# A change to a kernel

A Trainium2 kernel in raw Bass. Each change is traced through the code before it is run; then its result is given, and at the end why.

## The inputs

From the reference program:

~~~python
D_MODEL = 1024
BATCH = 1
SEQ = 1024
DEPTH = 2
DEC_BATCH = 1
DEC_SEQ = 32
PAST_LEN = 512
CHUNK = 64
HEAD_DIM = 64
MIX_WIDTH = D_MODEL
A_WIDTH = MIX_WIDTH // 2
N_HEADS_A = A_WIDTH // HEAD_DIM
N_KV_A = 2
GROUP_A = N_HEADS_A // N_KV_A
KV_WIDTH_A = N_KV_A * HEAD_DIM
WINDOW = 128
WINDOW_CHUNKS = WINDOW // CHUNK
SWA_CACHE = min(WINDOW, PAST_LEN)
ROPE_THETA = 10000.0
R_WIDTH = MIX_WIDTH - A_WIDTH
N_HEADS_R = R_WIDTH // HEAD_DIM
DECAY_LORA = max(32, int(round(1.8 * D_MODEL ** 0.5 / 32)) * 32)
AAA_LORA = max(32, int(round(1.8 * D_MODEL ** 0.5 / 32)) * 32)
GATE_LORA = max(32, int(round(0.6 * D_MODEL ** 0.8 / 32)) * 32)
RWKV_PROJ = 3 * R_WIDTH + DECAY_LORA + AAA_LORA + GATE_LORA
GN_EPS = 6.4e-4
IN_COLS = A_WIDTH + 2 * KV_WIDTH_A + RWKV_PROJ
MEM_LEN = 256
MEM_HEADS = 4
MEM_HEAD_DIM = 128
MEM_WIDTH = MEM_HEADS * MEM_HEAD_DIM
D_FF = -(-8 * D_MODEL // (3 * 256)) * 256
RMS_EPS = 1e-6
NEG_INF = -1e30
N_NORMS = 7
~~~

The reference program's inputs, by name, type and shape:

~~~text
x_prompt: float32 [1, 1024, 1024]
mem_prompt: float32 [1, 256, 1024]
x_sample: float32 [1, 32, 1024]
cache_swa_k: float32 [2, 1, 128, 2, 64]
cache_swa_v: float32 [2, 1, 128, 2, 64]
cache_mem_k: float32 [2, 1, 256, 4, 128]
cache_mem_v: float32 [2, 1, 256, 4, 128]
state_rwkv: float32 [2, 1, 8, 64, 64]
state_shift: float32 [2, 1, 1, 1824]
norm_gains: float32 [2, 7, 1024]
w_in: float32 [2, 1024, 2592]
attn_sink: float32 [2, 8]
shift_mu: float32 [2, 1824]
rwkv_vecs: float32 [2, 6, 512]
rwkv_rk: float32 [2, 8, 64]
rwkv_w2: float32 [2, 64, 512]
rwkv_a2: float32 [2, 64, 512]
rwkv_g2: float32 [2, 160, 512]
w_out: float32 [2, 1024, 1024]
w_mem_q: float32 [2, 1024, 512]
w_mem_kv: float32 [2, 1024, 1024]
w_mem_o: float32 [2, 512, 1024]
w_gate_up: float32 [2, 1024, 5632]
w_down: float32 [2, 2816, 1024]
~~~

## The kernel

This version passes the check below. Parts that the changes do not touch are left out, as marked.

~~~python
from contextlib import ExitStack
import numpy as np
import concourse.bass as bass
from concourse import mybir
F32 = mybir.dt.float32
F32R = mybir.dt.float32r
ALU = mybir.AluOpType
ACT = mybir.ActivationFunctionType
AX = mybir.AxisListType
P = 128
D_MODEL, SEQ, DEC_SEQ, DEPTH, PAST_LEN = 1024, 1024, 32, 2, 512
T = SEQ + DEC_SEQ
# ... lines 13 to 16 left out
LEVELS = 5
A_WIDTH, KV_A, R_WIDTH = 512, 128, 512
PAIRS = R_WIDTH // P
SPAN = 512
UNITS = SEQ // SPAN
ROW = SEQ + CHUNK
# ... lines 23 to 34 left out
C_ID, C_PERM, C_MEAN, C_BD, C_BDM, C_CEN = (i * P for i in range(6))
# ... lines 36 to 39 left out
C_AE = C_LV + LEVELS * 2 * CHUNK
# ... lines 41 to 43 left out
def constants():
# ... lines 45 to 50 left out
    c[:, C_BD:C_BD + P] = same
# ... lines 52 to 59 left out
    for n in range(LEVELS):
        s, at = 2 << n, C_LV + n * 2 * CHUNK
# ... lines 62 to 66 left out
        at = C_AE + it * 256
# ... lines 68 to 83 left out
def build(nc, io, ctx):
# ... lines 85 to 112 left out
    def S(name):
        if name.endswith("_psum"):
            name = "product_for_vector" if name in for_vector else "product_for_scalar"
        if name not in sems:
            sems[name] = ctx.enter_context(nc.semaphore(name))
        return sems[name]
    def give(e, *names):
        for name in names:
            e.sem_inc(S(name), 1)
    def bank(b, a=0, z=512):
        return PS[:, b * 512 + a:b * 512 + z]
# ... lines 124 to 131 left out
    def cst(at, w=P):
        return CST[:, at:at + w]
    ident, perm, mean = cst(C_ID), cst(C_PERM), cst(C_MEAN)
# ... lines 135 to 154 left out
    KK, RR, BB, KF, VV, GG, BON = range(7)
    def rows_of(j, a):
        return SAM[:, a, :] if j == PAIRS else MIX[:, (j % 2 * 7 + a) * ROW:(j % 2 * 7 + a + 1) * ROW]
    def kr_of(j):
        return SAM[:, 0:2, :] if j == PAIRS else MIX[:, j % 2 * 7 * ROW:(j % 2 * 7 + 2) * ROW].rearrange("p (a t) -> p a t", a=2)
    SETS = MIX[:, 0:14 * ROW].rearrange("p (a t) -> p a t", t=ROW)
    TOK = [MIX[:, 14 * ROW + u * 2560:14 * ROW + (u + 1) * 2560].rearrange("p (x a t) -> p x a t", x=4, a=5) for u in range(UNITS)]
    GBS = MIX[:, 14 * ROW + 5120:14 * ROW + 5632].rearrange("p (a t) -> p a t", a=2)
    STIN = MIX[:, 14 * ROW + 5632:14 * ROW + 5888].rearrange("p (j t) -> p j t", j=PAIRS)
# ... lines 164 to 166 left out
    DD, DD2, NN = (r1flat[:, r0 + i * ROW:r0 + (i + 1) * ROW] for i in range(3))
    EE = r1flat[:, r0 + 3 * ROW:r0 + 3 * ROW + 17 * 65].rearrange("p (c t) -> p c t", t=65)
    by_chunk = lambda x: x.rearrange("p (c t) -> p c t", t=CHUNK)
    TWA, SG1, SG2 = (R2[:, i, :] for i in range(3))
    SEG = r2flat[:, 3 * T:3 * T + ROW]
    LTM = r2flat[:, 3 * T + ROW:3 * T + ROW + 4096].rearrange("p (a t) -> p a t", a=4)
    GT, NEW, ST8 = (LTM[:, i, :].rearrange("p (k t) -> p k t", t=HEAD) for i in range(3))
    XX = [tflat[:, u * 1536:u * 1536 + 512].rearrange("p (g t) -> p g t", t=CHUNK) for u in range(UNITS)]
    T1 = [tflat[:, u * 1536 + 512:u * 1536 + 1024].rearrange("p (g t) -> p g t", t=CHUNK) for u in range(UNITS)]
    XT = [tflat[:, u * 1536 + 1024:u * 1536 + 1536].rearrange("p (g t) -> p g t", t=CHUNK) for u in range(UNITS)]
    PQ = [tflat[:, u * 1536:u * 1536 + 1024].rearrange("p (y t) -> p y t", t=P) for u in range(UNITS)]
    YSQ, YRS = tflat[:, 0:1024], tflat[:, 1536:2560]
    PARTS = ((0, 512), (512, SEQ), (SEQ, T))
    def units(j):
        return ((0, 2),) if j == PAIRS else ((0, 4), (1, 4))
    def chunk_count(j):
        return PAIRS if j == PAIRS else SEQ // CHUNK
    def masked_part(a, u):
        return LTM[:, a, u * 512:(u + 1) * 512].rearrange("p (g t) -> p g t", t=CHUNK)
    def blocks(tiles):
        for x in range(tiles):
            for h in range(2):
                for c in range(2):
# ... lines 190 to 197 stand in the diff
    PROW = AUX[:, 0:128]
    LW = AUX[:, 640:1024]
    SOUT = AUX[:, 0:256].rearrange("p (j t) -> p j t", j=PAIRS)
    SIO = [AUX[:, 384 + b * HEAD:384 + (b + 1) * HEAD] for b in range(2)]
    SHC = AUX[:, 1024:1056]
    xq = r2flat[:, 4 * T:8 * T]
    CKT = xq[:, 0:1024].rearrange("p (h k) -> p h k", h=4)
    CV = [x.rearrange("p (k d) -> p k d", k=2) for x in (xq[:, 1024:2048], tflat[:, 1536:2560])]
    CKR = xq[:, 2048:3072].rearrange("p (k d) -> p k d", k=2)
    CP = xq[:, 3072:4096].rearrange("p (h k) -> p h k", h=4)
    CPT = tflat[:, 0:1024].rearrange("p (h k q) -> p h k q", h=4, k=2)
    CQ = tflat[:, 1024:1536].rearrange("p (h q) -> p h q", h=4)
    MEMT = r2flat[:, 2 * T:2 * T + DB * MEM].rearrange("p (b t) -> p b t", b=DB)
    DOWN_BANKS = [6, 7, 0, 1, 2, 3, 4, 5]
    FIRST_RAW, RAW_BLOCKS = 10, 3 * PAIRS
    RAW_GROUPS = RAW_BLOCKS * CH
# ... lines 214 to 222 left out
    def _(e):
        def weight(slot, src, view=None):
# ... lines 225 to 244 left out
        with e.Fori(0, DEPTH) as l:
# ... lines 246 to 278 left out
            def pair_in(j):
                e.wait_ge(S("lw_free"), 1)
                e.sem_inc(S("lw_free"), -1)
# ... lines 282 to 284 left out
                for dst, src in parts:
                    e.dma_start(dst, src.rearrange("a r n -> (a r) n")[:, j * P:(j + 1) * P]).then_inc(S("lw_full"), 16)
# ... lines 287 to 298 left out
            for j in range(PAIRS):
# ... lines 300 to 307 left out
                e.dma_start(mix_dram[:, 4 + j, 0:SEQ], rows_of(j, RR)[:, 0:SEQ]).then_inc(S("mix_stored"), 16)
# ... lines 309 to 316 left out
            e.dma_start(mix_dram[:, 4:8, SEQ:T], rows_of(PAIRS, RR).rearrange("p (j t) -> p j t", j=PAIRS)[:, :, 0:DEC_SEQ]).then_inc(S("mix_stored"), 16)
            stored()
            give(e, "mix_saved")
            e.wait_ge(S("lw_free"), 1)
            e.sem_inc(S("lw_free"), -1)
# ... lines 322 to 347 left out
    def _(e):
# ... lines 349 to 367 left out
        with e.Fori(0, DEPTH) as l:
# ... lines 369 to 409 left out
            def rotary(n, c0):
# ... lines 411 to 413 left out
                e.tensor_tensor(RT[:, :, 0:n], R1[:, 0:6, tok], COS[:, tok].unsqueeze(1).broadcast_to([P, 6, n]), ALU.mult).then_inc(S("rt_ready"), 1)
# ... lines 415 to 471 left out
    def _(e):
        def claim(*banks):
            for b in banks:
                e.wait_ge(S(f"bank{b}"), 1)
                e.sem_inc(S(f"bank{b}"), -1)
        def transposes(items, b, name, claim=claim):
            claim(b)
            for n, (src, off) in enumerate(items):
# ... lines 480 to 490 left out
        def dense8(slot, b0, name, m=P, cw=CW, chunks=range(CH), first=True):
# ... lines 492 to 496 left out
            for c in chunks:
                claim(b0 + c)
                products(PS[0:m, (b0 + c) * 512:(b0 + c) * 512 + cw], lambda k, p: W[p][:, k, 0:m],
                         lambda k, p: H[p][:, k, c * cw:(c + 1) * cw], DB).then_inc(S(name), 1)
        def dense_pair(names=("dense_psum", "dense_psum")):
# ... lines 502 to 505 left out
            claim(0, 1, 2, 3, 4, 5)
# ... lines 507 to 516 left out
        def block_stats():
            claim(0, 1, 2)
# ... lines 519 to 525 left out
        def stats(n=T):
# ... lines 527 to 529 left out
            for c in range(n // cw):
                claim(c)
# ... lines 532 to 546 left out
        with e.Fori(0, DEPTH) as l:
# ... lines 548 to 568 left out
            def swapped(i, n):
                tok = bass.ds(i, n)
                claim(5, 6)
                e.matmul(PS[:, 2560:2560 + 4 * n].rearrange("p (a t) -> p a t", a=4), perm, R1[:, 0:4, tok], start=True, stop=True)
                e.matmul(PS[:, 3072:3072 + 2 * n].rearrange("p (a t) -> p a t", a=2), perm, R1[:, 4:6, tok], start=True, stop=True).then_inc(S("swap_psum"), 1)
            def scores(n, parts):
                e.wait_ge(S("qk_ready"), 1)
                e.sem_inc(S("qk_ready"), -1)
                for q in range(4):
                    if q % 2 == 0:
                        claim(2 + q // 2, 5 + q // 2)
# ... lines 580 to 591 left out
            def raw_group(d):
# ... lines 593 to 597 left out
                claim(b)
                products(bank(b, 0, CW), lambda k, p: W[p][:, k, :], lambda k, p: (HH, HL)[p][:, k, chunk(c)], DB).then_inc(S("dense_psum"), 1)
            def by_key(g, n, parts):
# ... lines 601 to 603 left out
                for b in range(2):
                    transposes([(SC[0:n, 4 * g + 2 * b + hh, col:col + nk], hh * 256 + kt * P) for hh in range(2)
                                for kt, (ks, col, nk) in enumerate(kparts)], b, "pT_psum")
            def weighted(n, parts):
# ... lines 608 to 610 left out
                claim(0)
                for q in range(4):
                    for kt, (ks, col, nk) in enumerate(kparts):
# ... lines 614 to 618 left out
            def keys_out(n, slot):
                claim(0)
# ... lines 621 to 667 left out
            held = set()
            def returned(b, *more):
                claim(b)
                held.update((b, *more))
            def take(*banks):
                for b in banks:
                    if b in held:
                        held.remove(b)
                    else:
                        claim(b)
            def turn(ins):
                ins.then_inc(S("pe_done"), 1)
                e.wait_ge(S("pe_done"), 1)
                e.sem_inc(S("pe_done"), -1)
            def scores(j, u, tiles, x0):
                for x in (x0, x0 + 1):
# ... lines 684 to 689 stand in the diff
                        for c in range(2):
                            tok = slice(u * SPAN + x * P + c * CHUNK, u * SPAN + x * P + (c + 1) * CHUNK)
                            for h in range(2):
                                p, r = slice(h * HEAD, (h + 1) * HEAD), slice(c * CHUNK, (c + 1) * CHUNK)
                                at = (b0 + h) * 512 + x % 2 * 256
                                out = PS[r, at:at + 256].rearrange("p (a t) -> p a t", a=4)
# ... lines 696 to 704 stand in the diff
                take(3 * u + 1)
                for x, h, g, c, r, p in blocks(tiles):
                    at = (3 * u + 1) * 512 + g * CHUNK
                    ins = e.matmul(PS[r, at:at + CHUNK], XT[u][r, g, :], CST[r, C_I64:C_I64 + CHUNK], start=True, stop=True)
                ins.then_inc(S("chain_for_scalar"), 1)
                take(3 * u)
                for x, h, g, c, r, p in blocks(tiles):
                    at = 3 * u * 512 + x * P + h * HEAD
                    ins = e.matmul(PS[r, at:at + HEAD], masked_part(1, u)[r, g, :], TOK[u][r, x, 2, h * HEAD:(h + 1) * HEAD], start=True, stop=True)
                ins.then_inc(S("chain_for_scalar"), 1)
            def level(j, s):
                for u, tiles in units(j):
                    returned(3 * u + 1)
                    if s == 0:
                        returned(3 * u)
                    take(3 * u)
# ... lines 721 to 724 left out
                for u, tiles in units(j):
# ... lines 726 to 728 left out
                    if s < LEVELS - 1:
# ... lines 730 to 739 left out
            def solved(j):
                for u, tiles in units(j):
                    returned(3 * u + 2)
                    b0 = 4 * u
                    for half in range(tiles // 2):
                        take(b0 + half)
                        for x, h, g, c, r, p in blocks(tiles):
                            if x // 2 == half:
                                at = (b0 + half) * 512 + (x % 2 * 2 + h) * P
# ... lines 749 to 751 left out
            def transitions(j):
                for u, tiles in units(j):
                    for half in range(tiles // 2):
                        returned(4 * u + half)
                    b0 = 2 - 2 * u
                    take(b0, b0 + 1)
                    for x, h, g, c, r, p in blocks(tiles):
                        at, pt = (b0 + c) * 512 + x * CHUNK, PQ[u][r, x * 2 + h, 0:HEAD]
# ... lines 760 to 785 left out
            def read_out(j, k, s):
                for h in range(2):
                    p, at = slice(h * HEAD, (h + 1) * HEAD), k * CHUNK
                    ins = e.matmul(PS[p, at:at + CHUNK], s[p, :], rows_of(j, RR)[p, k * CHUNK:(k + 1) * CHUNK],
# ... lines 790 to 804 left out
            def state_out(states):
                take(5)
                for n, s in enumerate(states):
# ... lines 808 to 839 left out
                e.wait_ge(S("state_ready"), 1)
                e.sem_inc(S("state_ready"), -1)
                held.add(4)
                state_out([ST8[:, PAIRS + k, :] for k in range(PAIRS)])
                returned(5)
            def finished(j):
                n = min(512, chunk_count(j) * CHUNK)
                for u, _ in units(j):
                    returned(u)
                    take(2 + u)
                    e.matmul(bank(2 + u, 0, n), cst(C_CEN), rows_of(j, RR)[:, u * 512:u * 512 + n], start=True, stop=True).then_inc(S("chain_for_scalar"), 1)
                for u, _ in units(j):
                    e.wait_ge(S("ysq_ready"), 1)
                    e.sem_inc(S("ysq_ready"), -1)
                    take(4 + u)
                    e.matmul(bank(4 + u, 0, n), cst(C_BDM), YSQ[:, u * 512:u * 512 + n], start=True, stop=True).then_inc(S("chain_for_scalar"), 1)
# ... lines 856 to 893 stand in the diff
                    e.sem_inc(S("set_ready"), -1)
                else:
                    e.wait_ge(S("sam_ready"), 1)
                    e.sem_inc(S("sam_ready"), -1)
# ... lines 898 to 922 stand in the diff
                give(e, f"bank{b}")
            e.wait_ge(S("shc_full"), 1)
            e.sem_inc(S("shc_full"), -1)
            claim(0)
            for g in range(2):
                ins = e.matmul(PS[g * 64:g * 64 + 16, 0:P], SHC[:, g * 16:(g + 1) * 16], ident, start=True, stop=True)
            ins.then_inc(S("shc_psum"), 1)
            barrier(e, "pe")
            dense_pair()
            with e.Fori(0, 3) as i:
                for s in range(2):
                    dense8(s, 3 * s, "dense_psum")
            stats()
            barrier(e, "pe")
            block_stats()
            dense_pair()
# ... lines 939 to 947 left out
            def cross_scores(n):
                e.wait_ge(S("cq_ready"), 1)
                e.sem_inc(S("cq_ready"), -1)
                claim(0, 1)
# ... lines 952 to 954 left out
            def cross_sums(n, group=0):
# ... lines 956 to 961 left out
                claim(4)
# ... lines 963 to 978 left out
            with e.Fori(0, 2) as i:
                for s in range(2):
# ... lines 981 to 983 left out
                    for o in range(2):
                        for c in range(CH):
                            claim(3 * o + c)
# ... lines 987 to 994 left out
            def down():
                for c in range(CH):
                    e.wait_ge(S("g_ready"), 1)
                    e.sem_inc(S("g_ready"), -1)
                    for k in range(2):
# ... lines 1000 to 1002 left out
                        for m in range(DB):
                            b = DOWN_BANKS[m]
                            if k == 0:
                                claim(b)
# ... lines 1007 to 1011 left out
                            elif m == DB - 1 and c == CH - 1:
# ... lines 1013 to 1032 left out
    def _(e):
# ... lines 1034 to 1039 left out
        def evac(slot, dst, m=P, cw=CW, ch=CH, name="dense_psum", b0=None, then=True):
            b0 = 3 * slot if b0 is None else b0
            for c in range(ch):
                e.wait_ge(S(name), 1)
                e.sem_inc(S(name), -1)
                for out, a, z in dst(c):
                    ins = copy(out, PS[0:m, (b0 + c) * 512 + a:(b0 + c) * 512 + z])
# ... lines 1047 to 1049 left out
                give(e, f"bank{b0 + c}")
            if then:
                split(slot)
        def inverse_root(dst, b0, eps, n=T):
            cw = CW if n == T else n
            for c in range(n // cw):
                e.wait_ge(S("var_psum"), 1)
                e.sem_inc(S("var_psum"), -1)
                e.activation(dst[:, c * cw:(c + 1) * cw], bank(b0 + c, 0, cw), ACT.Ln, bias=CST[:, eps:eps + 1]).then_inc(S("act_done"), 1)
                e.wait_ge(S("act_done"), 1)
                e.sem_inc(S("act_done"), -1)
                give(e, f"bank{b0 + c}")
            e.activation(dst[:, 0:n], dst[:, 0:n], ACT.Exp, scale=-0.5).then_inc(S("rms_ready"), 1)
        def square(src, s, n=T):
# ... lines 1064 to 1066 left out
        def squares(src, n=T):
# ... lines 1068 to 1078 left out
        def highs(src, n=T):
# ... lines 1080 to 1107 left out
        with e.Fori(0, DEPTH) as l:
# ... lines 1109 to 1148 left out
            for n, (s, m) in enumerate(((1, P), (0, P), (1, 32))):
# ... lines 1150 to 1173 left out
            def raw_group(d):
# ... lines 1175 to 1179 left out
                evac(slot, lambda _: [(STAGE[k % 4][:, chunk(c)], 0, CW)], ch=1, b0=b, then=False)
# ... lines 1181 to 1192 left out
            def by_key(g, n, kts):
                for b in range(2):
                    e.wait_ge(S("pT_psum"), 1)
                    e.sem_inc(S("pT_psum"), -1)
                    for kt, nk in enumerate(kts):
# ... lines 1198 to 1271 left out
            def settled(ins):
                ins.then_inc(S("act_done"), 1)
                e.wait_ge(S("act_done"), 1)
                e.sem_inc(S("act_done"), -1)
# ... lines 1276 to 1300 left out
            def state_out(j):
                from_psum("so_out")
                if j < PAIRS:
                    settled(copy(SIO[j % 2], PS[:, 2560:2560 + HEAD]))
                else:
                    settled(copy(SOUT, PS[:, 2560:2560 + PAIRS * HEAD].rearrange("p (j t) -> p j t", j=PAIRS)))
                give(e, "bank5", "state_out")
            def finished(j):
                n = min(512, chunk_count(j) * CHUNK)
                for u, _ in units(j):
                    from_psum("chain_for_scalar")
                    copy(rows_of(j, RR)[:, u * 512:u * 512 + n], bank(u, 0, n)).then_inc(S(f"bank{u}"), 1)
                for u, _ in units(j):
                    from_psum("chain_for_scalar")
                    e.activation(YSQ[:, u * 512:u * 512 + n], bank(2 + u, 0, n), ACT.Square).then_inc(S("ysq_ready"), 1)
                for u, _ in units(j):
                    from_psum("chain_for_scalar")
# ... lines 1318 to 1326 stand in the diff
                        ins = e.activation(dst, src, ACT.Sigmoid, bias=vec(RV_AT, which, j))
                    else:
                        ins = copy(dst, src)
                    ins.then_inc(S(f"bank{b}"), 1)
            def raw_row(j, b, dst):
                e.wait_ge(S(f"rkv_full{b}"), 32)
                e.sem_inc(S(f"rkv_full{b}"), -32)
                copy(RKV[b][:, SEQ + 1:SEQ + 2], vec(SH_AT, b, j))
                copy(SHC[:, 4 * b + j:4 * b + j + 17:16], RKV[b][:, SEQ:T + 2:33])
                e.activation(dst[:, SEQ:T], RKV[b][:, SEQ + 2:T + 2], ACT.Copy, scale=one_less(b, j))
                e.activation(dst[:, 0:SEQ], RKV[b][:, 1:SEQ + 1], ACT.Copy, scale=one_less(b, j)).then_inc(S("row_ready"), 1)
            def prepare(j, piece):
# ... lines 1339 to 1373 stand in the diff
                from_psum("set_act")
                s, t = slice(j * CHUNK, (j + 1) * CHUNK), slice(SEQ, ROW)
                a = j % 2 * 7
                copy(SAM[:, :, s], SETS[:, a:a + 5, t])
                copy(GBS[:, :, s], SETS[:, a + 5:a + 7, t])
                settled(copy(SEC[:, j:j + 5:4], EC[:, j % 2, 36:38]))
                if j == PAIRS - 1:
                    give(e, "sam_ready", "sam_dve")
            def pair(j):
                for u, tiles in units(j):
                    for x0 in range(0, tiles, 2):
                        scores(j, u, x0)
                identities(j)
                ahead = j + 1 if j < PAIRS else j
                prepare(ahead, 0)
                for u, tiles in units(j):
                    first_inverse(j, u, tiles)
                prepare(ahead, 1)
                for s in range(LEVELS):
# ... lines 1393 to 1404 stand in the diff
                pair(j)
            e.wait_ge(S("y_saved"), 2)
            e.sem_inc(S("y_saved"), -2)
            give(e, "shc_full")
            e.wait_ge(S("shc_psum"), 1)
            e.sem_inc(S("shc_psum"), -1)
            for g in range(2):
                ins = copy(AUX[g * 64:g * 64 + 16, 256:384], PS[g * 64:g * 64 + 16, 0:P])
            ins.then_inc(S("act_done"), 1)
            e.wait_ge(S("act_done"), 1)
            e.sem_inc(S("act_done"), -1)
            give(e, "bank0", "shc_ready")
            barrier(e, "act")
            for b in range(DB):
                e.wait_ge(S("mix_act"), 1)
# ... lines 1420 to 1486 left out
            with e.Fori(0, 2) as i:
                for s in range(2):
                    for o in range(2):
                        evac(s, lambda c: [(R2[:, bass.ds((i * 2 + s) * 2 + o, 1), chunk(c)].rearrange("p a t -> p (a t)"), 0, CW)],
                             b0=3 * o, then=(o == 1))
# ... lines 1492 to 1561 left out
    def _(e):
# ... lines 1563 to 1589 left out
        def scaled(dst, src, gain, n=T):
            return e.scalar_tensor_tensor(out=dst, in0=src, scalar=PRM[:, gain:gain + 1], in1=TMP[:, 0, 0:n], op0=ALU.mult, op1=ALU.mult)
        in_tmp = lambda b: TMP[:, 1 + b % 2, :]
        in_r2 = lambda b: R2[:, b, :]
        def normed(src, which, t, n=T):
            g = G_AT + which * DB
# ... lines 1596 to 1605 left out
        def add_normed(which, then=True):
            for b in range(DB):
                scaled(R2[:, b, :], R2[:, b, :], G_AT + which * DB + b).then_inc(S("dve_done"), 1)
# ... lines 1609 to 1650 left out
        with e.Fori(0, DEPTH) as l:
# ... lines 1652 to 1674 left out
            def shifted(dst, mu, sh, m=P):
# ... lines 1676 to 1689 left out
                e.scalar_tensor_tensor(out=dst[:, 0:SEQ], in0=dst[:, 0:SEQ], scalar=mu, in1=PRAW[0:m, 1:SEQ + 1], op0=ALU.mult, op1=ALU.add).then_inc(S("dve_done"), 1)
                e.wait_ge(S("dve_done"), 1)
                e.sem_inc(S("dve_done"), -1)
                e.scalar_tensor_tensor(out=dst[:, SEQ:T], in0=dst[:, SEQ:T], scalar=mu, in1=PRAW[0:m, SEQ + 2:T + 2], op0=ALU.mult, op1=ALU.add).then_inc(S("dve_done"), 1)
# ... lines 1694 to 1701 left out
            for b, (dst, m) in enumerate(((TWA, P), (SG1, P), (SG2[0:32, :], 32))):
# ... lines 1703 to 1715 left out
            def rotary(i, n, slot):
# ... lines 1717 to 1719 left out
                e.tensor_tensor(RU[:, 0:4, 0:n], PS[:, 2560:2560 + 4 * n].rearrange("p (a t) -> p a t", a=4), sn, ALU.mult)
                e.tensor_tensor(RU[:, 4:6, 0:n], PS[:, 3072:3072 + 2 * n].rearrange("p (a t) -> p a t", a=2), sn[:, 0:2, :], ALU.mult).then_inc(S("dve_done"), 1)
# ... lines 1722 to 1731 left out
            def masked(g, n, width, mask):
# ... lines 1733 to 1739 left out
                if mask is None:
                    e.tensor_scalar(dst, src, HEAD ** -0.5, None, ALU.mult).then_inc(S("dve_done"), 1)
# ... lines 1742 to 1744 left out
                else:
                    e.scalar_tensor_tensor(out=dst, in0=src, scalar=HEAD ** -0.5, in1=mask.unsqueeze(1).broadcast_to([n, 4, width]),
                                                op0=ALU.mult, op1=ALU.add).then_inc(S("dve_done"), 1)
# ... lines 1748 to 1753 left out
                e.scalar_tensor_tensor(out=ST[0:n, at + 4:at + 8], in0=ST[0:n, at:at + 4], scalar=-1.0, in1=ST[0:n, 48 + 4 * g:52 + 4 * g],
                                            op0=ALU.mult, op1=ALU.min).then_inc(S("dve_done"), 1)
# ... lines 1756 to 1761 left out
            def normalised(g, n, width):
# ... lines 1763 to 1772 left out
                e.tensor_tensor(s, s, ST[0:n, at + 16:at + 20].unsqueeze(2).broadcast_to([n, 4, width]), ALU.mult).then_inc(S("prob_ready"), 1)
# ... lines 1774 to 1779 left out
            e.tensor_scalar(ST[:, 48:56], ST[:, 40:48], -1.0, None, ALU.mult).then_inc(S("dve_done"), 1)
            e.wait_ge(S("dve_done"), 1)
            e.sem_inc(S("dve_done"), -1)
            def raw_lows(groups):
                for d in groups:
# ... lines 1785 to 1812 left out
            def settled(ins):
                ins.then_inc(S("dve_done"), 1)
                e.wait_ge(S("dve_done"), 1)
                e.sem_inc(S("dve_done"), -1)
            def wait_for(name, n=1):
                e.wait_ge(S(name), n)
                e.sem_inc(S(name), -n)
            bits = lambda at: CST[:, at:at + CHUNK].bitcast(mybir.dt.uint32)
            def scores(j, u, x0):
                b0 = 2 + x0 // 2 % 2 * 2
                wait_for("chain_for_vector", 2)
                src = PS[:, b0 * 512:(b0 + 2) * 512].rearrange("p (g a t) -> p g a t", g=4, a=4)
# ... lines 1825 to 1827 left out
                settled(e.tensor_tensor(dst, src, mask, ALU.mult))
                give(e, f"bank{b0}")
# ... lines 1830 to 1833 left out
            def level(j, s):
                at = C_LV + s * 2 * CHUNK
                for u, tiles in units(j):
                    n = 2 * tiles
                    for k, (x, m) in enumerate(((XX[u], at + CHUNK), (XT[u], at))):
                        if k == 1 or s < LEVELS - 1:
# ... lines 1840 to 1843 left out
            def transitions(j):
                for u, tiles in units(j):
                    wait_for("chain_for_vector")
                    b0, n = 2 - 2 * u, tiles * CHUNK
                    src = PS[:, b0 * 512:(b0 + 2) * 512].rearrange("p (c t) -> p c t", c=2)
# ... lines 1849 to 1851 left out
                    r = rows_of(j, RR)[:, u * SPAN:u * SPAN + 2 * n].rearrange("p (x c t) -> p c x t", c=2, t=CHUNK)
                    e.tensor_tensor(r, r, src[:, :, 256:256 + n].rearrange("p c (x t) -> p c x t", t=CHUNK), ALU.add).then_inc(S(f"bank{b0}"), 1)
# ... lines 1854 to 1856 left out
                e.tensor_tensor(NEW[:, 0:k, :].rearrange("p (x c) t -> p c x t", c=2),
                                PS[:, 1024:2048].rearrange("p (c t) -> p c t", c=2)[:, :, 0:k // 2 * HEAD].rearrange("p c (x t) -> p c x t", t=HEAD),
                                decay, ALU.mult).then_inc(S("bank2"), 1)
            def step(j, k):
                wait_for("chain_for_vector")
                e.scalar_tensor_tensor(out=state(k + 1), in0=PS[:, 2048:2048 + HEAD], scalar=EC[:, j % 2, 20 + k:21 + k], in1=NEW[:, k, :],
                                       op0=ALU.mult, op1=ALU.add).then_inc(S("state_ready"), 1)
            def sample_states():
                spread = lambda at: SEC[:, at:at + 4].unsqueeze(2).broadcast_to([P, PAIRS, HEAD])
                wait_for("chain_for_vector")
                e.tensor_tensor(ST8[:, 0:PAIRS, :], PS[:, 2560:2560 + PAIRS * HEAD].rearrange("p (k t) -> p k t", t=HEAD), spread(4), ALU.mult).then_inc(S("bank5"), 1)
                wait_for("chain_for_vector")
                settled(e.tensor_tensor(ST8[:, PAIRS:2 * PAIRS, :], PS[:, 2048:2048 + PAIRS * HEAD].rearrange("p (k t) -> p k t", t=HEAD), spread(0), ALU.mult))
                e.tensor_tensor(ST8[:, PAIRS:2 * PAIRS, :], ST8[:, PAIRS:2 * PAIRS, :], NEW[:, 0:PAIRS, :], ALU.add).then_inc(S("state_ready"), 1)
            def finished(j):
                y = rows_of(j, RR)
                wait_for("yrs_ready")
                if j < PAIRS:
                    for u in range(2):
                        a, z = u * 512, u * 512 + 512
                        settled(e.scalar_tensor_tensor(out=y[:, a:z], in0=bank(2 + u), scalar=vec(RV_AT, 4, j), in1=YRS[:, a:z], op0=ALU.mult, op1=ALU.mult))
                        give(e, f"bank{2 + u}")
                    y, gg, bon = y[:, 0:SEQ], rows_of(j, GG)[:, 0:SEQ], rows_of(j, BON)[:, 0:SEQ]
                    settled(e.scalar_tensor_tensor(out=y, in0=y, scalar=vec(RV_AT, 5, j), in1=bon, op0=ALU.add, op1=ALU.add))
                else:
                    n = PAIRS * CHUNK
                    gg, bon = GBS[:, 0, :], GBS[:, 1, :]
                    settled(e.tensor_tensor(y, bank(2, 0, n), YRS[:, 0:n], ALU.mult))
                    give(e, "bank2")
                    spread = lambda q: PRM[:, RV_AT + 4 * q:RV_AT + 4 * q + 4].unsqueeze(2).broadcast_to([P, PAIRS, CHUNK])
                    settled(e.tensor_tensor(by_chunk(y), by_chunk(y), spread(4), ALU.mult))
                    settled(e.tensor_tensor(by_chunk(y), by_chunk(y), spread(5), ALU.add))
                    settled(e.tensor_tensor(y, y, bon, ALU.add))
                e.tensor_tensor(y, y, gg, ALU.mult).then_inc(S("y_ready"), 1)
            def raw_row(j, b, dst):
                mu = vec(MU_AT, b, j)
                wait_for("row_ready")
# ... lines 1894 to 1907 stand in the diff
                    e.tensor_copy(ST[:, 0:16], d[:, 0:16, 31])
                    settled(e.tensor_copy(ST[:, 16:17], DD[:, SEQ + 15:SEQ + 16]))
                    e.tensor_tensor(ec[:, 16:17], DD[:, T - 1:T], ST[:, 16:17], ALU.subtract)
                    e.tensor_copy(ec[:, 17:18], ST[:, 16:17])
# ... lines 1912 to 1950 stand in the diff
                for u, tiles in units(j):
                    for x0 in range(0, tiles, 2):
                        scores(j, u, x0)
# ... lines 1954 to 1971 stand in the diff
                finished(j)
            SETS_PAD = SETS[:, :, T:ROW]
            e.memset(SETS_PAD, 0.0)
            e.memset(r1flat[:, r0:r0 + 3 * ROW].rearrange("p (a t) -> p a t", t=ROW)[:, :, T:ROW], 0.0)
            e.memset(r1flat[:, 0:r0].rearrange("p (a t) -> p a t", a=3)[:, :, 0:1], 0.0)
            e.tensor_scalar(PC[:, 0:12], PRM[:, MU_AT:MU_AT + 12], -1.0, 1.0, ALU.mult, ALU.add)
            e.tensor_scalar(PC[:, 12:16], PRM[:, RV_AT + 12:RV_AT + 16], -1.0, 1.0, ALU.mult, ALU.add)
# ... lines 1979 to 1985 stand in the diff
            barrier(e, "dve")
            for b in range(DB):
                e.wait_ge(S("hh_ready"), 1)
                e.sem_inc(S("hh_ready"), -1)
                e.tensor_tensor(HL[:, b, :], R2[:, b, :], HH[:, b, :].bitcast(F32), ALU.subtract).then_inc(S("dve_done"), 1)
                e.wait_ge(S("dve_done"), 1)
                e.sem_inc(S("dve_done"), -1)
                give(e, "h_ready")
            give(e, "r2_free")
            e.memset(TMP[:, 2, :], 0.0).then_inc(S("dve_done"), 1)
            e.wait_ge(S("dve_done"), 1)
            e.sem_inc(S("dve_done"), -1)
            with e.Fori(0, 4) as i:
                for s in range(2):
                    lo(s)
# ... lines 2001 to 2008 left out
            def cross_probs(n):
# ... lines 2010 to 2014 left out
                e.tensor_scalar(ST[0:n, 4:8], ST[0:n, 0:4], -float(P) ** -0.5, None, ALU.mult).then_inc(S("dve_done"), 1)
# ... lines 2016 to 2023 left out
                e.tensor_tensor(CP[0:n, :, :], CP[0:n, :, :], ST[0:n, 0:4].unsqueeze(2).broadcast_to([n, 4, MEM]), ALU.mult).then_inc(S("dve_done"), 1)
# ... lines 2025 to 2065 left out
            def group(first):
                for f in range(2):
                    lo(0)
                    for c in range(CH):
# ... lines 2070 to 2075 left out
                        e.tensor_tensor(TMP[:, 1, chunk(c)], TMP[:, 0, chunk(c)], bank(3 + c, 0, CW), ALU.mult).then_inc(S("dve_done"), 1)
# ... lines 2077 to 2134 left out
~~~

## The check

Each version is built for the chip and then run in the instruction-level simulator with its race detector on. The run must end, and the outputs must be finite and agree with the reference within bounds. A version can fail by a data race, a semaphore race, a deadlock, NaN or inf, wrong values, a read of memory that it has not written, or a refusal by the build. The simulator fills memory that was never written with NaN and refuses most reads of bytes that still belong to an earlier tile.

## Change 1, to the kernel above

~~~diff
--- before.py
+++ after.py
@@ -190,8 +190,10 @@
                     yield x, h, x // 2 * 4 + h * 2 + x % 2, c, slice(c * CHUNK, (c + 1) * CHUNK), slice(h * HEAD, (h + 1) * HEAD)
     def state(k):
         return NEW[:, 0, :] if k == 1 else ST8[:, k - 1, :]
-    def part_bank(n):
-        return 6 + n % 2
+    def part_of(n):
+        which, part = divmod(n, 3)
+        a, z = (PARTS if which < 3 else PARTS[0:2] + ((SEQ, ROW),))[part]
+        return which, a, z, 6 + n % 2
     def vec(at, n, j):
         return PRM[:, at + 4 * n + j:at + 4 * n + j + 1]
     one_less = lambda n, j: PC[:, 4 * n + j:4 * n + j + 1]
@@ -684,6 +686,8 @@
                     transposes([(rows_of(j, a)[:, u * SPAN + x * P:u * SPAN + (x + 1) * P], o * P) for o, a in enumerate((BB, KF, VV, KK))],
                                x % 2, "chain_for_scalar", take)
                 b0 = 2 + x0 // 2 % 2 * 2
+                if u > 0:
+                    returned(b0, b0 + 1)
                 take(b0, b0 + 1)
                 for x in (x0, x0 + 1):
                     for key, parts in ((BB, slice(0, 4, 3)), (KF, slice(1, 3))):
@@ -696,9 +700,6 @@
                                 ins = e.matmul(out[:, parts, :], rows_of(j, key)[p, tok], kr_of(j)[p, :, tok], start=True, stop=True)
                                 if x == x0 + 1 and key == KF and c == 1:
                                     ins.then_inc(S("chain_for_vector"), 1)
-                returned(0)
-                returned(1)
-                returned(b0, b0 + 1)
             def first_inverse(j, u, tiles):
                 e.wait_ge(S("xt0_ready"), 1)
                 e.sem_inc(S("xt0_ready"), -1)
@@ -856,38 +857,26 @@
                 for u, _ in units(j):
                     returned(4 + u)
                     returned(2 + u)
-            def lora(j, which):
-                if j == PAIRS:
-                    return
-                if which == 0:
-                    e.wait_ge(S("lw_full"), 64)
-                    e.sem_inc(S("lw_full"), -64)
-                for n, (a, z) in enumerate(PARTS):
-                    b = part_bank(3 * which + n)
+            def prepare(j, *groups):
+                for n in groups if j < PAIRS else ():
+                    which, a, z, b = part_of(n)
+                    if n == 0:
+                        e.wait_ge(S("lw_full"), 64)
+                        e.sem_inc(S("lw_full"), -64)
+                    elif n in (9, 12):
+                        ready = "ksq_ready" if n == 9 else "rkp_ready"
+                        e.wait_ge(S(ready), 1)
+                        e.sem_inc(S(ready), -1)
                     claim(b)
                     out = bank(b, 0, z - a)
                     if which < 2:
                         p = slice(which * 64, which * 64 + 64)
                         e.matmul(out, LW[p, 0:P], TWA[p, a:z], start=True, stop=True).then_inc(S("z_out"), 1)
-                    else:
+                    elif which == 2:
                         e.matmul(out, LW[:, P:2 * P], SG1[:, a:z], start=True, stop=False)
                         e.matmul(out, LW[0:32, 2 * P:3 * P], SG2[0:32, a:z], start=False, stop=True).then_inc(S("z_out"), 1)
-            def head_sums(j, src, at, ready, name):
-                if j == PAIRS:
-                    return
-                e.wait_ge(S(ready), 1)
-                e.sem_inc(S(ready), -1)
-                for n, (a, z) in enumerate(((0, 512), (512, SEQ), (SEQ, ROW))):
-                    b = part_bank(at + n)
-                    claim(b)
-                    e.matmul(bank(b, 0, z - a), cst(C_BD), src[:, a:z], start=True, stop=True).then_inc(S(name), 1)
-            def prepare(j, piece):
-                if piece < 3:
-                    lora(j, piece)
-                elif piece == 4:
-                    head_sums(j, NN, 9, "ksq_ready", "sums_for_vector")
-                elif piece == 6:
-                    head_sums(j, DD2, 12, "rkp_ready", "sums_for_vector")
+                    else:
+                        e.matmul(out, cst(C_BD), (NN if which == 3 else DD2)[:, a:z], start=True, stop=True).then_inc(S("sums_for_vector"), 1)
             def pair(j):
                 if j < PAIRS:
                     e.wait_ge(S("set_ready"), 1)
@@ -898,25 +887,32 @@
                 for u, tiles in units(j):
                     for x0 in range(0, tiles, 2):
                         scores(j, u, tiles, x0)
+                for b in (0, 1):
+                    returned(b)
+                returned(2, 3)
+                if j < PAIRS:
+                    returned(4, 5)
                 ahead = j + 1 if j < PAIRS else j
-                prepare(ahead, 0)
+                prepare(ahead, 0, 1)
                 for u, tiles in units(j):
                     first_inverse(j, u, tiles)
-                prepare(ahead, 1)
-                for s in range(LEVELS):
+                prepare(ahead, 2, 3)
+                for s, groups in enumerate(((4, 5), (6, 7), (8,), (), (9, 10))):
                     level(j, s)
-                    prepare(ahead, 2 + s)
+                    prepare(ahead, *groups)
                 solved(j)
                 transitions(j)
+                prepare(ahead, 11, 12)
                 if j < PAIRS:
                     for k in range(1, SEQ // CHUNK):
                         step(j, k)
+                        if k == 3:
+                            prepare(ahead, 13, 14)
                     last_state(j)
                 else:
                     sample_states()
                 finished(j)
-            for piece in range(7):
-                prepare(0, piece)
+            prepare(0, *range(15))
             for j in range(PAIRS + 1):
                 pair(j)
             for b in sorted(held):
@@ -1318,9 +1314,9 @@
                     settled(e.activation(YRS[:, u * 512:u * 512 + n], bank(4 + u, 0, n), ACT.Ln, bias=CST[:, C_EPS + 1:C_EPS + 2]))
                     give(e, f"bank{4 + u}")
                 e.activation(YRS[:, 0:n * len(units(j))], YRS[:, 0:n * len(units(j))], ACT.Exp, scale=-0.5).then_inc(S("yrs_ready"), 1)
-            def lora(j, which):
-                for n, (a, z) in enumerate(PARTS):
-                    b = part_bank(3 * which + n)
+            def lora(j, *groups):
+                for n in groups:
+                    which, a, z, b = part_of(n)
                     from_psum("z_out")
                     src, dst = bank(b, 0, z - a), (DD2, rows_of(j, BB), rows_of(j, GG))[which][:, a:z]
                     if which < 2:
@@ -1339,35 +1335,37 @@
                 if j == PAIRS:
                     return
                 ec = EC[:, j % 2, :]
-                if piece == 0:
-                    lora(j, 0)
+                if piece == 1:
+                    lora(j, 0, 1)
+                elif piece == 2:
+                    lora(j, 2, 3)
                     give(e, "dec_ready")
                     if j >= 2:
                         e.wait_ge(S("y_saved"), 1)
                         e.sem_inc(S("y_saved"), -1)
                     raw_row(j, 0, rows_of(j, RR))
-                elif piece == 1:
-                    lora(j, 1)
-                elif piece == 2:
-                    lora(j, 2)
-                    give(e, "lw_free")
+                elif piece == 3:
+                    lora(j, 4, 5)
+                    raw_row(j, 1, rows_of(j, KF))
+                elif piece == 4:
+                    lora(j, 6, 7)
                     from_psum("dd_ready")
                     e.activation(EE[:, :, 1:65], by_chunk(DD), ACT.Exp, scale=-DECAY)
                     e.activation(EE[:, :, 0], ST[:, 0:17], ACT.Exp, scale=DECAY)
                     e.activation(ec[:, 20:38], ec[:, 0:18], ACT.Exp, scale=-DECAY)
                     e.activation(DD, DD, ACT.Exp, scale=DECAY).then_inc(S("exp_done"), 1)
-                elif piece == 3:
-                    raw_row(j, 1, rows_of(j, KF))
+                elif piece == 5:
+                    lora(j, 8)
+                    give(e, "lw_free")
                     from_psum("kf_ready")
                     settled(e.activation(rows_of(j, KK), rows_of(j, KF), ACT.Copy, scale=vec(RV_AT, 2, j)))
                     e.activation(NN, rows_of(j, KK), ACT.Square).then_inc(S("ksq_ready"), 1)
                     e.activation(DD2, rows_of(j, BB), ACT.Identity, scale=vec(RV_AT, 3, j), bias=one_less(3, j)).then_inc(S("rate_ready"), 1)
-                elif piece == 4:
+                    raw_row(j, 2, rows_of(j, VV))
+                elif piece == 8:
                     from_psum("ksum_ready")
                     settled(e.activation(NN, NN, ACT.Ln))
                     e.activation(NN, NN, ACT.Exp, scale=-0.5).then_inc(S("knorm_ready"), 1)
-                elif piece == 5:
-                    raw_row(j, 2, rows_of(j, VV))
             def sample_rows(j):
                 if j == PAIRS:
                     return
@@ -1393,12 +1391,13 @@
                     level(j, s)
                     prepare(ahead, 2 + s)
                 solved(j)
+                prepare(ahead, 8)
                 state_out(j)
                 finished(j)
                 sample_rows(ahead)
             give(e, "lw_free")
             from_psum("mix_clear")
-            for piece in range(7):
+            for piece in range(9):
                 prepare(0, piece)
             sample_rows(0)
             for j in range(PAIRS + 1):
@@ -1894,14 +1893,24 @@
                 e.scalar_tensor_tensor(out=dst[:, SEQ:T], in0=RKV[b][:, SEQ + 1:T + 1], scalar=mu, in1=dst[:, SEQ:T], op0=ALU.mult, op1=ALU.add)
                 settled(e.scalar_tensor_tensor(out=dst[:, 0:SEQ], in0=RKV[b][:, 0:SEQ], scalar=mu, in1=dst[:, 0:SEQ], op0=ALU.mult, op1=ALU.add))
                 give(e, "rkv_free")
+            def sums(j, *groups):
+                for n in groups:
+                    which, a, z, b = part_of(n)
+                    wait_for("sums_for_vector")
+                    if which == 3:
+                        settled(e.tensor_scalar(NN[:, a:z], bank(b, 0, z - a), 1e-24, None, ALU.max))
+                        give(e, f"bank{b}")
+                        if z == ROW:
+                            give(e, "ksum_ready")
+                    else:
+                        e.tensor_tensor(rows_of(j, BON)[:, a:z], rows_of(j, VV)[:, a:z], bank(b, 0, z - a), ALU.mult).then_inc(S(f"bank{b}"), 1)
             def prepare(j, piece):
                 if j == PAIRS:
                     return
                 kk, rr, bb, kf, vv, gg, bon = (rows_of(j, a) for a in range(7))
                 ec = EC[:, j % 2, :]
-                if piece == 0:
+                if piece == 3:
                     raw_row(j, 0, rr)
-                elif piece == 1:
                     wait_for("dec_ready")
                     settled(e.tensor_tensor_scan(DD, SEG, DD2, 0.0, ALU.mult, ALU.add))
                     d = by_chunk(DD)
@@ -1912,39 +1921,31 @@
                     settled(e.tensor_tensor(ec[:, 0:16], d[:, 0:16, 63], ST[:, 0:16], ALU.subtract))
                     e.tensor_tensor(ec[:, 0:15], ec[:, 0:15], ST[:, 1:16], ALU.add)
                     e.tensor_tensor(d, d, ST[:, 0:17].unsqueeze(2).broadcast_to([P, 17, CHUNK]), ALU.subtract).then_inc(S("dd_ready"), 1)
-                elif piece == 3:
+                elif piece == 4:
                     raw_row(j, 1, kf)
                     give(e, "kf_ready")
-                elif piece == 4:
-                    for n, (a, z) in enumerate(((0, 512), (512, SEQ), (SEQ, ROW))):
-                        b = part_bank(9 + n)
-                        wait_for("sums_for_vector")
-                        settled(e.tensor_scalar(NN[:, a:z], bank(b, 0, z - a), 1e-24, None, ALU.max))
-                        give(e, f"bank{b}")
-                    give(e, "ksum_ready")
-                elif piece == 5:
+                elif piece == 7:
+                    sums(j, 9, 10)
+                    wait_for("exp_done")
+                    settled(e.tensor_tensor(bb, bb, DD, ALU.mult))
+                elif piece == 6:
                     wait_for("rate_ready")
                     settled(e.tensor_tensor(kf, kf, DD2, ALU.mult))
                     e.scalar_tensor_tensor(out=DD2, in0=rr, scalar=vec(RK_AT, 0, j), in1=kf, op0=ALU.mult, op1=ALU.mult).then_inc(S("rkp_ready"), 1)
                     raw_row(j, 2, vv)
-                elif piece == 6:
-                    for n, (a, z) in enumerate(((0, 512), (512, SEQ), (SEQ, ROW))):
-                        b = part_bank(12 + n)
-                        wait_for("sums_for_vector")
-                        e.tensor_tensor(bon[:, a:z], vv[:, a:z], bank(b, 0, z - a), ALU.mult).then_inc(S(f"bank{b}"), 1)
-                elif piece == 7:
-                    wait_for("exp_done")
-                    settled(e.tensor_tensor(bb, bb, DD, ALU.mult))
                 elif piece == 8:
+                    sums(j, 11, 12)
+                elif piece == 9:
+                    sums(j, 13, 14)
                     wait_for("knorm_ready")
                     settled(e.tensor_tensor(kk, kk, NN, ALU.mult))
-                elif piece == 9:
+                elif piece == 10:
                     settled(e.tensor_tensor(bb, bb, kk, ALU.mult))
-                elif piece == 10:
+                elif piece == 11:
                     settled(e.tensor_tensor(by_chunk(kk), by_chunk(kk), EE[:, :, 0:64], ALU.mult))
-                elif piece == 11:
+                elif piece == 12:
                     settled(e.tensor_tensor(kf, kf, DD, ALU.mult))
-                elif piece == 12:
+                elif piece == 13:
                     settled(e.tensor_tensor(by_chunk(rr), by_chunk(rr), EE[:, :, 1:65], ALU.mult))
                     give(e, "set_ready", "set_act")
             def pair(j):
@@ -1954,18 +1955,17 @@
                 ahead = j + 1 if j < PAIRS else j
                 for u, tiles in units(j):
                     first_inverse(j, u, tiles)
-                prepare(ahead, 0)
-                prepare(ahead, 1)
                 for s in range(LEVELS):
                     level(j, s)
                     prepare(ahead, 2 + s)
                 prepare(ahead, 7)
                 transitions(j)
+                prepare(ahead, 8)
                 if j < PAIRS:
                     for k in range(1, SEQ // CHUNK):
                         step(j, k)
-                        if k % 3 == 0:
-                            prepare(ahead, 7 + k // 3)
+                        if k >= 5 and k % 2 == 1 and k < 14:
+                            prepare(ahead, 7 + k // 2)
                 else:
                     wait_for("sam_dve")
                     sample_states()
@@ -1979,7 +1979,7 @@
             settled(e.memset(SEG, 1.0))
             settled(e.memset(SEG[:, 0:ROW:CHUNK], 0.0))
             give(e, "rkv_free", "rkv_free", "rkv_free", "mix_clear")
-            for piece in range(13):
+            for piece in range(14):
                 prepare(0, piece)
             for j in range(PAIRS + 1):
                 pair(j)
~~~

### Trace

1. The hunks in order.
- `part_bank` becomes `part_of(n)`, giving group, range and bank 6 or 7.
- TensorE `scores`: `returned(b0, b0+1)` moves to the front for `u > 0`, and the returns at the end go.
- TensorE `prepare` takes group numbers and merges `lora` and `head_sums` (LW, TWA, SG1, SG2, NN, DD2).
- TensorE `pair`: returns of banks 0 to 5 follow all scores, and groups are spread over levels, transitions and step 3.
- ScalarE `lora` takes groups, its pieces are renumbered 1 to 5 and 8, `lw_free` moves, and `prepare(ahead, 8)` follows `solved`.
- VectorE gains `sums`, has pieces 3, 4 and 6 to 13, and gets a new step condition. The opening loops run 9 and 14 pieces.

2. Does `part_of` keep ranges and banks? n=0 gives (0, 0, 512, 6); n=5 gives (1, 1024, 1056, 7); n=8 gives (2, 1024, 1056, 6). For n=9: (3, 0, 512, 7); n=11: (3, 1024, 1088, 7); n=14: (4, 1024, 1088, 6). The old calls `part_bank(3*which+n)`, `part_bank(9+n)` and `part_bank(12+n)` name the same banks. The widest output is 512 fp32 columns, one bank. All three engines use the one function.

3. Bank credits in `scores`, j=0, `held` empty. For u=0, x0=0, `take` claims 0, 1, 2 and 3 from free credits. For x0=2, banks 0 and 1 are claimed after ScalarE's copies, and 4 and 5 from free credits. For u=1, x0=0, `returned(2, 3)` claims only bank 2, which VectorE gives by `give(e, f"bank{b0}")`, and `take(2, 3)` removes both from `held`. For x0=2 the same happens with 4 and 5. At the end `returned(0)`, `returned(1)`, `returned(2, 3)` and `returned(4, 5)` follow. Bank 2 has two gives and two later claims; bank 4 likewise. Bank 0 sees four transposes: three takes after the first, plus one return.

4. For j=1, `finished(0)` has returned 0 to 5, so the u=0 takes come from `held`. For j=4 `units` is `((0, 2),)`: only 0 to 3 are taken, and 4 and 5 stay held from `finished(3)`. `if j < PAIRS: returned(4, 5)` avoids claiming a bank nobody gives. `first_inverse` then finds 1, 0, 4 and 3 held.

5. Can TensorE now overwrite scores VectorE is still reading? The second block uses 4 and 5, not 2 and 3. The third reuses 2 and 3 only after `returned(b0, b0 + 1)`, whose give follows the `settled` multiply of both banks. No same-bank access is left unordered.

6. `chain_for_vector` can now reach 4 while VectorE waits for 2. Can another increment meet the wait? All come from TensorE, whose matmuls complete in program order according to the Trainium skill's TensorE page, so the second increment is always the one that meets it. The decrement of 2 leaves the next pair of increments.

7. ScalarE may reach `identities` earlier relative to VectorE's scores. Does that expose YRS, which shares `tflat` with XX and XT? `finished` on TensorE ends with `returned(2 + u)`, given by VectorE after the settled read of YRS. The next pair's transposes follow it. The bodies of `identities` and the mask destination are left out. The old code already left the last score block unordered with `identities`; now the u=0, x0=2 block and the first u=1 block can be as well. The printed lines show no shared bytes.

8. Groups on TensorE against consumers. TensorE: 0,1 | 2,3 | 4,5 | 6,7 | 8 | none | 9,10 | 11,12 | 13,14. ScalarE: piece 1 takes 0,1 after `first_inverse`; pieces 2 to 5 take 2,3 / 4,5 / 6,7 / 8 after levels 0 to 3. VectorE: piece 7 takes 9,10, piece 8 takes 11,12 and piece 9 takes 13,14. Every group is issued and consumed once in order.

9. Deadlock by claims. Group 2 needs 0 consumed: ScalarE piece 1 depends on TensorE's `first_inverse`, already issued. Groups 6,7 need 4,5, taken in piece 3 after level 1. Group 9 needs bank 7 from group 7 (piece 4) and `ksq_ready` from piece 5; group 10 needs bank 6 from group 8. Group 11 needs group 9, consumed in VectorE piece 7 before `transitions`. Group 12 needs `rkp_ready` from piece 6 and group 10. Groups 13,14 need 11,12, consumed before VectorE's steps.

10. ScalarE piece 8 blocks on `ksum_ready` after `solved`. Could TensorE's transitions need ScalarE then? Their printed claims need only ScalarE's `solved`, already passed. VectorE reaches piece 8 after its transitions, and TensorE issues group 11 right after its own. `if z == ROW` gives `ksum_ready` only for group 11, because it sits under `which == 3`.

11. Other handshakes. ScalarE piece 4 waits `dd_ready`, from VectorE piece 3 after level 1, which needs `row_ready` and `dec_ready` from ScalarE piece 2. ScalarE piece 5 waits `kf_ready` from VectorE piece 4. VectorE piece 6 waits `rate_ready` from ScalarE piece 5. The chain points backwards throughout. `row_ready` may stand at 2 now; both increments come from ScalarE's FIFO in order, and RKV buffers have separate full semaphores.

12. VectorE step pieces: k=5, 7, 9, 11, 13 give 9, 10, 11, 12, 13. All run, and `set_ready` and `set_act` come last. In the opening, `range(14)` reaches 13 and ScalarE's `range(9)` reaches 8. TensorE's 15 groups run there under the same credits.

13. Data order. `dec_ready` is a bare `give` after unsettled activations writing DD2. VectorE calls `raw_row(j, 0, rr)` first, and its `row_ready` is attached to a ScalarE activation issued after groups 0 to 3, so those writes have finished.

14. BB: piece 7 multiplies `bb` by DD after `exp_done`, which comes before ScalarE reads BB into DD2. Piece 6 has already waited `rate_ready`, attached to that read. Group 3 now writes BB before `y_saved`; that wait protects RR, which the store reads, and BB of pair j-2 was read last long before. GG is written from group 6 on, after `y_saved`.

15. NN: VectorE writes the clamped sums from the banks to columns 0 to 1023 while group 11 reads 1024 to 1087, disjoint. ScalarE's Ln waits for all three. DD2: the next pair's group 0 write follows `z_out`, raised after group 14 read DD2. BON needs VV, settled in piece 6, before group 12.

16. `lw_free` moves past group 8, the last reader of LW; its `z_out` has been waited for. There are still five gives and five waits. The sync bodies are partly left out, but `pair_in` waits for the credit of an earlier preparation, whose remaining needs were issued before it.

17. Weighing: no certain fault appears. The riskiest access is the score matmuls' reuse of banks 2 to 5 in the second unit, closed by `returned(b0, b0 + 1)` under `u > 0`. The remaining doubt is the looser order of ScalarE's `identities` against VectorE's score writes, in unseen lines. The forecast is a pass.

Verdict before the run: it passes the check (chance of passing: 82 in 100).

### Result

The version passed the check. It also gave the right result on a Trainium2 chip.

## Why change 1 passed

A near version deadlocked:

~~~text
DeadlockException: Deadlock detected!
simulate(): machine quiescent with 5 timeline(s) still parked — deadlock:
  Core 0: PE waits for ACT, ACT waits for PE.
  The program has branches, so an instruction said to be still to come may never run.
  Core 0: PE is stuck at I-4034 (EventSemaphore, just before kernel.py:870): bank6 (Sem181) is 0 and must be >= 1. ACT I-12303 (Activation, kernel.py:1332) adds 1 on each pass of its loop, and ACT is stuck in that loop at I-12401; 57 more instructions would add to it.
[cut]
~~~

From that version to this one (the hunks that bear on the fault; 8 others are left out):

~~~diff
--- before.py
+++ after.py
@@ -191,6 +191,8 @@
     def state(k):
         return NEW[:, 0, :] if k == 1 else ST8[:, k - 1, :]
-    def part_bank(n):
-        return 6 + n % 2
+    def part_of(n):
+        which, part = divmod(n, 3)
+        a, z = (PARTS if which < 3 else PARTS[0:2] + ((SEQ, ROW),))[part]
+        return which, a, z, 6 + n % 2
     def vec(at, n, j):
         return PRM[:, at + 4 * n + j:at + 4 * n + j + 1]
@@ -856,12 +858,14 @@
                     returned(4 + u)
                     returned(2 + u)
-            def lora(j, which):
-                if j == PAIRS:
-                    return
-                if which == 0:
-                    e.wait_ge(S("lw_full"), 64)
-                    e.sem_inc(S("lw_full"), -64)
-                for n, (a, z) in enumerate(PARTS):
-                    b = part_bank(3 * which + n)
+            def prepare(j, *groups):
+                for n in groups if j < PAIRS else ():
+                    which, a, z, b = part_of(n)
+                    if n == 0:
+                        e.wait_ge(S("lw_full"), 64)
+                        e.sem_inc(S("lw_full"), -64)
+                    elif n in (9, 12):
+                        ready = "ksq_ready" if n == 9 else "rkp_ready"
+                        e.wait_ge(S(ready), 1)
+                        e.sem_inc(S(ready), -1)
                     claim(b)
                     out = bank(b, 0, z - a)
@@ -869,23 +873,9 @@
                         p = slice(which * 64, which * 64 + 64)
                         e.matmul(out, LW[p, 0:P], TWA[p, a:z], start=True, stop=True).then_inc(S("z_out"), 1)
-                    else:
+                    elif which == 2:
                         e.matmul(out, LW[:, P:2 * P], SG1[:, a:z], start=True, stop=False)
                         e.matmul(out, LW[0:32, 2 * P:3 * P], SG2[0:32, a:z], start=False, stop=True).then_inc(S("z_out"), 1)
-            def head_sums(j, src, at, ready, name):
-                if j == PAIRS:
-                    return
-                e.wait_ge(S(ready), 1)
-                e.sem_inc(S(ready), -1)
-                for n, (a, z) in enumerate(((0, 512), (512, SEQ), (SEQ, ROW))):
-                    b = part_bank(at + n)
-                    claim(b)
-                    e.matmul(bank(b, 0, z - a), cst(C_BD), src[:, a:z], start=True, stop=True).then_inc(S(name), 1)
-            def prepare(j, piece):
-                if piece < 3:
-                    lora(j, piece)
-                elif piece == 6:
-                    head_sums(j, NN, 9, "ksq_ready", "sums_for_vector")
-                elif piece == 7:
-                    head_sums(j, DD2, 12, "rkp_ready", "sums_for_vector")
+                    else:
+                        e.matmul(out, cst(C_BD), (NN if which == 3 else DD2)[:, a:z], start=True, stop=True).then_inc(S("sums_for_vector"), 1)
             def pair(j):
                 if j < PAIRS:
@@ -904,23 +894,24 @@
                     returned(4, 5)
                 ahead = j + 1 if j < PAIRS else j
-                prepare(ahead, 0)
+                prepare(ahead, 0, 1)
                 for u, tiles in units(j):
                     first_inverse(j, u, tiles)
-                prepare(ahead, 1)
-                for s in range(LEVELS):
+                prepare(ahead, 2, 3)
+                for s, groups in enumerate(((4, 5), (6, 7), (8,), (), (9, 10))):
                     level(j, s)
-                    prepare(ahead, 2 + s)
+                    prepare(ahead, *groups)
                 solved(j)
-                prepare(ahead, 7)
                 transitions(j)
+                prepare(ahead, 11, 12)
                 if j < PAIRS:
                     for k in range(1, SEQ // CHUNK):
                         step(j, k)
+                        if k == 3:
+                            prepare(ahead, 13, 14)
                     last_state(j)
                 else:
                     sample_states()
                 finished(j)
-            for piece in range(8):
-                prepare(0, piece)
+            prepare(0, *range(15))
             for j in range(PAIRS + 1):
                 pair(j)
@@ -1346,5 +1337,7 @@
                 ec = EC[:, j % 2, :]
                 if piece == 1:
-                    lora(j, 0)
+                    lora(j, 0, 1)
+                elif piece == 2:
+                    lora(j, 2, 3)
                     give(e, "dec_ready")
                     if j >= 2:
~~~

Banks 6 and 7 hold one preparation group each. The next group on a bank passes `claim(b)` only after the consumer's increment. The easiest break is before `first_inverse`. TensorE issues `prepare(ahead, 0, 1)` there, one group per bank. Group 2, which needs bank 6 again, comes in `prepare(ahead, 2, 3)`, after TensorE's `first_inverse`. ScalarE empties groups 0 and 1 in piece 1, after its own `first_inverse`.

The near version called `prepare(ahead, 0)`, which ran `lora` over all three `PARTS`: banks 6, 7, 6. The third claim needed ScalarE's piece 1. That sat behind ScalarE's `first_inverse`, which needs products TensorE had not issued. The message agrees: PE waits for ACT, ACT for PE, `bank6 (Sem181) is 0 and must be >= 1`. It does not print ACT's awaited semaphore, so placing ACT in `first_inverse` is likely, not shown.

The deciding rule comes from the code: a claim may depend only on a consumer whose own earlier waits do not need work that TensorE has yet to issue. The later groups keep it: 11 needs group 9, consumed in VectorE's piece 7 before `transitions`, and 13 and 14 need 11 and 12, both consumed in its piece 8, after `transitions` and before its steps.

The trace in hindsight. The forecast was right. Step 9 decided it: group 2 needs group 0 consumed, and ScalarE's piece 1 depends on a `first_inverse` that TensorE has already issued. Step 7 rested on left-out lines, the body of `identities` and the mask destination. Step 16 rested partly on left-out sync lines. The passing run settles both doubts for the simulated version, and the chip gave the right result too. The trace named no second fault.

To carry over. When pieces that share two PSUM banks are regrouped across engines, count the claims per bank ahead of each chain stage. Check that the consumer freeing a reused bank does not itself wait for a stage the claiming engine has yet to issue.
